# A change to a kernel

A Trainium2 kernel in raw Bass for eight cores. Each change is traced through the code before it is run; then its result is given, and at the end why.

## The inputs

From the reference program:

~~~python
D_MODEL = 1024
BATCH = 8
SEQ = 2048
DEPTH = 1
DEC_BATCH = 32
DEC_SEQ = 16
S5_GROUP = 16
S5_GROUPS = 32
S5_WIDTH = S5_GROUP * S5_GROUPS
S5_STATE = 64
LRU_WIDTH = D_MODEL
LRU_HEADS = 16
LRU_HEAD_DIM = LRU_WIDTH // LRU_HEADS
LRU_C = 8.0
CONV_W = 4
IN_COLS = 2 * S5_WIDTH + 2 * LRU_WIDTH + 2 * D_MODEL
EPS = 1e-6
DT_MIN = 1e-3
DT_MAX = 1e-1
def setup_inputs(seed: int = 0) -> dict:
    key = jax.random.key(seed)
    ks = jax.random.split(key, 32)
    f = jnp.float32
    nrm = lambda k, s, sc: sc * jax.random.normal(k, s, f)
    x_prompt = nrm(ks[0], (BATCH, SEQ, D_MODEL), 1.0)
    x_sample = nrm(ks[1], (DEC_BATCH, DEC_SEQ, D_MODEL), 1.0)
    state_s5 = nrm(ks[2], (DEPTH, DEC_BATCH, S5_GROUPS, S5_STATE, 2), 0.3)
    state_lru = nrm(ks[3], (DEPTH, DEC_BATCH, LRU_WIDTH), 0.5)
    state_conv = nrm(ks[4], (DEPTH, DEC_BATCH, CONV_W - 1, LRU_WIDTH), 1.0)
    ln_gain = 1.0 + nrm(ks[5], (DEPTH, D_MODEL), 0.05)
    w_in = nrm(ks[6], (DEPTH, D_MODEL, IN_COLS), D_MODEL ** -0.5)
    s5_lambda_re = -0.5 * jnp.exp(nrm(ks[7], (DEPTH, S5_GROUPS, S5_STATE), 0.05))
    s5_lambda_im = (math.pi * jnp.arange(S5_STATE, dtype=f)[None, None, :]
                    + nrm(ks[8], (DEPTH, S5_GROUPS, S5_STATE), 0.02))
    s5_log_dt = jax.random.uniform(ks[9], (DEPTH, S5_GROUPS), f,
                                   math.log(DT_MIN), math.log(DT_MAX))
    s5_b_re = nrm(ks[10], (DEPTH, S5_GROUPS, S5_STATE, S5_GROUP), (2.0 * S5_GROUP) ** -0.5)
    s5_b_im = nrm(ks[11], (DEPTH, S5_GROUPS, S5_STATE, S5_GROUP), (2.0 * S5_GROUP) ** -0.5)
    s5_c_re = nrm(ks[12], (DEPTH, S5_GROUPS, S5_GROUP, S5_STATE), S5_STATE ** -0.5)
    s5_c_im = nrm(ks[13], (DEPTH, S5_GROUPS, S5_GROUP, S5_STATE), S5_STATE ** -0.5)
    s5_d = nrm(ks[14], (DEPTH, S5_GROUPS, S5_GROUP), 1.0)
    w_glu = nrm(ks[15], (DEPTH, S5_WIDTH, S5_WIDTH), S5_WIDTH ** -0.5)
    b_glu = nrm(ks[16], (DEPTH, S5_WIDTH), 0.01)
    conv_w = nrm(ks[17], (DEPTH, CONV_W, LRU_WIDTH), CONV_W ** -0.5)
    conv_b = nrm(ks[18], (DEPTH, LRU_WIDTH), 0.01)
    lru_wa = nrm(ks[19], (DEPTH, LRU_HEADS, LRU_HEAD_DIM, LRU_HEAD_DIM), LRU_HEAD_DIM ** -0.5)
    lru_ba = nrm(ks[20], (DEPTH, LRU_HEADS, LRU_HEAD_DIM), 0.01)
    lru_wx = nrm(ks[21], (DEPTH, LRU_HEADS, LRU_HEAD_DIM, LRU_HEAD_DIM), LRU_HEAD_DIM ** -0.5)
    lru_bx = nrm(ks[22], (DEPTH, LRU_HEADS, LRU_HEAD_DIM), 0.01)
    a_c = jax.random.uniform(ks[23], (DEPTH, LRU_WIDTH), f, 0.9, 0.999)
    a_base = a_c ** (1.0 / LRU_C)
    lru_lambda = jnp.log(a_base) - jnp.log1p(-a_base)
    w_pa = nrm(ks[24], (DEPTH, S5_WIDTH, D_MODEL), S5_WIDTH ** -0.5)
    w_pb = nrm(ks[25], (DEPTH, LRU_WIDTH, D_MODEL), LRU_WIDTH ** -0.5)
    w_out = nrm(ks[26], (DEPTH, D_MODEL, D_MODEL), D_MODEL ** -0.5)
    final_gain = 1.0 + nrm(ks[27], (D_MODEL,), 0.05)
    return {'x_prompt': x_prompt, 'x_sample': x_sample, 'state_s5': state_s5,
            'state_lru': state_lru, 'state_conv': state_conv, 'ln_gain': ln_gain,
            'w_in': w_in, 's5_lambda_re': s5_lambda_re, 's5_lambda_im': s5_lambda_im,
            's5_log_dt': s5_log_dt, 's5_b_re': s5_b_re, 's5_b_im': s5_b_im,
            's5_c_re': s5_c_re, 's5_c_im': s5_c_im, 's5_d': s5_d, 'w_glu': w_glu,
            'b_glu': b_glu, 'conv_w': conv_w, 'conv_b': conv_b, 'lru_wa': lru_wa,
            'lru_ba': lru_ba, 'lru_wx': lru_wx, 'lru_bx': lru_bx, 'lru_lambda': lru_lambda,
            'w_pa': w_pa, 'w_pb': w_pb, 'w_out': w_out, 'final_gain': final_gain}
~~~

## The kernel

This version passes the check below. Parts that the changes do not touch are left out, as marked.

~~~python
import numpy as np
import concourse.bass as bass
import concourse.mybir as mybir
from concourse.bass_utils import run_bass_kernel_spmd
F32 = mybir.dt.float32
BF16 = mybir.dt.bfloat16
I32 = mybir.dt.int32
AF = mybir.ActivationFunctionType
ALU = mybir.AluOpType
NCORES = 8
D = 1024
NTOK = 2048 + 64
NT, HB, NU = 704, 352, 3
NC = NT // 8
NPC = 80
NBLK, NPAIR = 17, 9
RING, AHEAD = 8, 6
NXR = 12
PAD, GB = 4, 358
# ... lines 20 to 26 stand in the diff
        self.ap = ap
        self.off = off
    def take(self, shape, dt=F32):
        n = int(np.prod(shape[1:]))
        words = (n + 1) // 2 if dt == BF16 else n
        assert self.off + words <= self.ap.shape[1], (self.off, words, self.ap.shape)
        v = self.ap[:, self.off:self.off + words]
        self.off += words
        if dt != F32:
            v = v.bitcast(dt)
        if len(shape) == 3:
            v = v.rearrange("p (a b) -> p a b", b=shape[2])
        elif len(shape) == 4:
            v = v.rearrange("p (a b c) -> p a b c", b=shape[2], c=shape[3])
        return v
class Chain:
    def __init__(self, eng, sem):
        self.eng, self.sem, self.n, self.prior = eng, sem, 0, None
    def ready(self):
        if self.prior is not None:
            self.eng.wait_ge(*self.prior)
        return self.eng
    def put(self, ins, sem=None):
        if sem is None:
            self.n += 1
            ins.then_inc(self.sem, 1)
            self.prior = (self.sem, self.n)
        else:
# ... lines 55 to 105 stand in the diff
            yield "ub", j, 0
        if j > 0:
# ... lines 108 to 136 left out
def zbs(a, b):
    for n in range(a, b):
        yield "zb", n // 3, n % 3
FRONT = ("norm", "ua", "za", "zb", "ub", "merge", "out")
COLS = {"ua": 0, "za": 4, "ub": 8, "zb": 16, "ga": 24, "gb": 32, "pa": 40, "pb": 48}
def tables():
    front, side, ring = {}, {}, []
    nf = ns = 0
    for stage, k, u in plan():
        if stage in FRONT:
            front[stage, k, u] = nf
            nf += 1
        names = {"merge": ["gb", "pa", "pb"]}.get(stage, [stage])
# ... lines 150 to 156 stand in the diff
    return front, side, ring
def build_program():
    nc = bass.Bass("TRN2", target_bir_lowering=False)
    def din(name, shape, dt=F32):
        return nc.dram_tensor(name, list(shape), dt, kind="ExternalInput").ap()
# ... lines 162 to 165 left out
    def sb(name, shape, dt=F32):
        return nc.alloc_sbuf_tensor(name, list(shape), dt).ap()
    def sem(name):
        return nc.alloc_semaphore(name)
    x_all = din("x_all", [NTOK, D])
    w_in_h = din("w_in_h", [40, 128, 1024])
    w_glu_h = din("w_glu_h", [128, 4, 512])
# ... lines 173 to 177 left out
    fvec_h = din("fvec_h", [128, NFV])
    ln_h = din("ln_h", [128, D])
    fg_h = din("fg_h", [128, D])
# ... lines 181 to 189 stand in the diff
    st_halo_h = din("st_halo_h", [128, 8, 5, 3])
    st_s5_h = din("st_s5_h", [128, 2, 16, 5])
# ... lines 192 to 198 left out
    ybz_w = sb("ybz_w", [128, 8448])
    gz_w = sb("gz_w", [128, 4224])
    ring = [sb(f"ring{i}", [128, 1024], BF16) for i in range(RING)]
    wab_w = sb("wab_w", [128, 1024])
# ... lines 203 to 209 stand in the diff
    hst = sb("hst", [128, 8, 5])
    halo = sb("halo", [128, 8, 5, 3])
# ... lines 212 to 218 stand in the diff
    sza = gz_w.bitcast(BF16).rearrange("p (j t) -> p j t", j=4)
    wa_bd = wab_w[:, 0:512].bitcast(BF16).rearrange("p (a b) -> p a b", b=128)
    wx_bd = wab_w[:, 512:1024].bitcast(BF16).rearrange("p (a b) -> p a b", b=128)
    w_glu = glu_w.bitcast(BF16).rearrange("p (a b) -> p a b", b=512)
# ... lines 223 to 233 stand in the diff
    sga = [R[:, off:off + 1056].bitcast(BF16) for off in [4224 + 1056 * k for k in range(4)] + [1056 * k for k in range(4)]]
    A = Arena(R, T_off)
# ... lines 236 to 238 left out
    A = Arena(R, T_off)
# ... lines 240 to 243 left out
    xr = [A.take([128, D]) for _ in range(3)]
    fg = A.take([128, D])
# ... lines 246 to 280 stand in the diff
    cvec = A.take([128, NC])
# ... lines 282 to 287 stand in the diff
    def bc_last(ap2, n):
        return ap2.unsqueeze(2).broadcast_to([128, ap2.shape[1], n])
    def bc_mid(ap2, n):
        return ap2.unsqueeze(1).broadcast_to([128, n, ap2.shape[1]])
    def grp(ap4, two, gi):
        return ap4[two * 64:two * 64 + 64, gi, :, :].rearrange("p a b -> p (a b)")
# ... lines 294 to 297 left out
    def ss(key):
        return slot[2 + side[key] % 2]
# ... lines 300 to 315 left out
    def gated(key, u):
# ... lines 317 to 326 stand in the diff
    s_f, s_s = sem("f"), sem("s")
    s_wd = [sem(f"wd{i}") for i in range(RING)]
    s_ua, s_za, s_zb, s_ga = (sem(n) for n in ("uad", "zad", "zbd", "gad"))
    s_du = [sem(f"du{u}") for u in range(NU)]
    s_u8 = [sem(f"u8{u}") for u in range(NU)]
    s_dy = [sem(f"dy{u}") for u in range(NU)]
    s_ya = [sem(f"ya{u}") for u in range(NU)]
    s_zd, s_z1, s_v, s_spf, s_sp, s_ge, s_gsg, s_gtm, s_yg = (
        sem(n) for n in ("zd", "z1", "v", "spf", "spd", "ge", "gsgd", "gtmd", "yg"))
    s_ub, s_hp, s_cv, s_xcb, s_xcm, s_r, s_i, s_a2, s_a, s_q, s_g1, s_gg, s_gap, s_scan, s_yb, s_hst = (
        sem(n) for n in ("ubd", "hp", "cv", "xcbd", "xcmd", "r", "i", "a2d", "a", "q", "g1", "ggd", "gapd", "scan", "ybd", "hstd"))
# ... lines 338 to 341 left out
    fdone, sdone = [], []
    for stage, k, u in plan():
# ... lines 344 to 359 left out
        elif stage == "out":
            fdone.append((s_ra, k + 1))
# ... lines 362 to 368 stand in the diff
            sdone += [(s_ge, 4 * u + 2 * k + q + 1) for q in range(2)]
# ... lines 370 to 373 left out
    def sp(e):
# ... lines 375 to 377 left out
        def xload(b):
            n, r0 = rows_of(b)
# ... lines 380 to 414 stand in the diff
            elif stage == "shout":
                e.wait_ge(s_ge, 4 * u + 4)
                e.dma_start(out=d_y[u], in_=U8[u].rearrange("p a i c -> p a (i c)")).then_inc(s_dy[u], 16)
# ... lines 418 to 449 left out
    def pe(e):
# ... lines 451 to 455 left out
        def bank_cd(key):
            s = side[key]
            if s >= 2:
                e.wait_ge(*sdone[s - 2])
            return ss(key)
# ... lines 461 to 473 left out
        e.wait_ge(s_vset, 1)
        for stage, k, u in plan():
            key = (stage, k, u)
            n3 = 3 * k + u
            if stage == "norm":
                psv = bank_ab(key).bitcast(BF16).rearrange("p (b k t) -> p b k t", b=2, t=128)
                for b in range(2 * k, min(2 * k + 2, NBLK)):
# ... lines 481 to 487 stand in the diff
                    e.wait_ge(s_hT, 3 * u + 3)
                win(stage, k, u, bank_ab(key)).then_inc(s_f, 1)
            elif stage == "ga":
                win(stage, k, u, bank_cd((stage, k, u, 0))).then_inc(s_s, 1)
            elif stage == "ub":
                if n3 == 0:
                    e.wait_ge(s_pad, 1)
# ... lines 495 to 501 left out
                if u == 2:
                    for kk in range(8):
# ... lines 504 to 523 stand in the diff
                    e.wait_ge(s_u8[u], 128)
                if u == 0:
                    e.wait_ge(s_bce, 2 * k + 2)
                for q in range(2):
                    psv = bank_cd((stage, k, u, q)).rearrange("p (b x) -> p b x", b=2)[:, :, 0:HB].rearrange("p b (g r c) -> p b g r c", g=2, r=2)
                    for gl in range(4):
                        gp = 8 * k + 4 * q + gl
                        for w in range(2):
                            g = 2 * gp + w
                            for r in range(2):
                                m = e.matmul(psv[64 * w:64 * w + 64, gl // 2, gl % 2, r, :], lhsT=BcT[:, gp, r, 64 * w:64 * w + 64],
                                             rhs=U8[u][:, g % 8, g // 8, :], start=True, stop=True)
# ... lines 536 to 554 stand in the diff
                    e.wait_ge(s_glw, 16)
# ... lines 556 to 599 left out
            elif stage == "out":
# ... lines 601 to 605 left out
                for h in range(2):
                    for kk in range(8):
# ... lines 608 to 619 stand in the diff
        def squares(k):
            for b in range(2 * k, min(2 * k + 2, NBLK)):
                m, _ = rows_of(b)
                st = statA[0:m, b % 4, :]
                e.wait_ge(s_xl[b % 4], 16 * (b // 4 + 1))
                if b >= 4:
                    e.wait_ge(s_f, front["norm", b // 2 - 2, (b // 2 - 2) // 3] + 1)
                    e.wait_ge(s_xb, b - 3)
                e.activation(out=xsb[b % 4][0:m, :], in_=xt[b % 4][0:m, :], func=AF.Square, accum_out=st[:, 0:1]).then_inc(s_sq, 1)
                e.wait_ge(s_sq, b + 1)
                e.activation(out=st[:, 1:2], in_=st[:, 0:1], func=AF.Sqrt, bias=1e-6, scale=1.0 / D).then_inc(s_sd, 1)
        squares(0)
        for stage, k, u in plan():
# ... lines 633 to 635 left out
                e.wait_ge(s_f, front[key] + 1)
# ... lines 637 to 646 stand in the diff
                if k < NPAIR - 1:
                    e.copy(out=hT[:, :, r0:r0 + 256].rearrange("p k (b t) -> p b k t", b=2), in_=psv).then_inc(s_hT, 1)
                else:
# ... lines 650 to 674 stand in the diff
                    psv = ss((stage, k, u, q)).rearrange("p (b x) -> p b x", b=2)[:, :, 0:HB].rearrange("p b (g c) -> p b g c", g=4)
                    e.activation(out=U8[u][:, :, 2 * k + q, :].rearrange("p (g w) c -> p w g c", w=2), in_=psv, func=AF.Gelu_apprx_tanh).then_inc(s_ge, 1)
            elif stage == "glu":
                for q in range(4):
                    e.wait_ge(s_s, side[stage, k, u, q] + 1)
                    g = halves(ss((stage, k, u, q)))
                    e.activation(out=g, in_=g, func=AF.Tanh, bias=hv[:, 24 + q:25 + q], scale=0.5).then_inc(s_gsg, 1)
# ... lines 682 to 749 left out
    def dve(e):
        c = Chain(e, s_vs)
        def tt(out, a, b, op, to=None):
            c.put(c.ready().tensor_tensor(out=out, in0=a, in1=b, op=op), to)
        def ts(out, a, s1, op0, s2=None, op1=None):
            if op1 is None:
                c.put(c.ready().tensor_scalar(out=out, in0=a, scalar1=s1, scalar2=None, op0=op0))
            else:
                c.put(c.ready().tensor_scalar(out=out, in0=a, scalar1=s1, scalar2=s2, op0=op0, op1=op1))
        def cp(out, a):
            c.put(c.ready().tensor_copy(out=out, in_=a))
        def norm(b):
            n, _ = rows_of(b)
            st = statA[0:n, b % 4, :]
            if b == 0:
                e.wait_ge(s_ln, 16)
            e.wait_ge(s_sd, b + 1)
# ... lines 767 to 790 stand in the diff
        ts(angt, angt, 1.0 / TWO_PI, ALU.mult)
        tt(KA, bc_last(are, NK), bc_mid(kvec, 16), ALU.mult, to=s_ka)
        tt(KG, bc_last(angt, NK), bc_mid(kvec, 16), ALU.mult)
# ... lines 794 to 843 stand in the diff
        tt(zv, zv, xv, ALU.mult)
# ... lines 845 to 851 left out
        c.put(c.ready().scalar_tensor_tensor(out=pv, in0=pv, scalar=2.0, in1=yv, op0=ALU.mult, op1=ALU.add))
        ts(clam, pv, -8.0, ALU.mult)
        ts(hv[:, 0:8], fvec[:, FV_BA:FV_BA + 8], 0.5, ALU.mult)
# ... lines 855 to 912 stand in the diff
                    e.memset(R8T[:, :, 80:88:2], 0.0).then_inc(s_vs, 1)
                    e.wait_ge(s_vs, c.n + 3)
                nf = 1 if u < 2 else 5
                for q in range(2):
                    sl = slice(4 * q, 4 * q + 4)
                    psv = ss((stage, k, u, q)).rearrange("p (b x) -> p b x", b=2)[:, :, 0:HB].rearrange("p b (g r c) -> p b g r c", g=2, r=2)
                    four = lambda ap: ap[:, sl, :].rearrange("p (b g) c -> p b g c", b=2)
                    e.wait_ge(s_s, side[stage, k, u, q] + 1)
# ... lines 921 to 1062 left out
    def pool(e):
        src = {"ua": 0, "za": 4, "ub": 8, "zb": 16, "ga": 24, "gb": 32}
        def load(n):
            name, k = wl[n]
            if n >= RING:
# ... lines 1068 to 1070 left out
                else:
                    if was == "ga":
                        e.wait_ge(s_s, side[was, kw, 2, 0] + 1)
                    else:
                        e.wait_ge(s_f, front["merge" if was == "gb" else was, kw, 2] + 1)
            if name == "pa":
                e.dma_start(out=ring[n % RING][:, 0:512], in_=w_pa_h[k]).then_inc(s_wd[n % RING], 16)
            elif name == "pb":
# ... lines 1079 to 1119 stand in the diff
                n8 = place[stage, k] + AHEAD
                if RING <= n8 < len(wl):
                    load(n8)
            elif stage == "merge" and u == 2:
                for name in ("gb", "pa", "pb"):
                    n8 = place[name, k] + AHEAD
# ... lines 1126 to 1132 stand in the diff
                e.wait_ge(s_scan, k)
                e.tensor_copy(out=hst[:, k - 1, 0:1], in_=rb[(k - 1) % 2][:, 2047:2048])
                e.tensor_copy(out=hst[:, k - 1, 1:5], in_=gaps(rb[(k - 1) % 2])[:, :, 18]).then_inc(s_hst, 1)
            elif stage == "merge" and u == 2 and 3 <= k:
                if k == 3:
                    e.wait_ge(s_ma, 12)
                    for kk in range(8):
                        e.dma_start(out=w_out[:, kk, :], in_=w_out_h[:, kk, :]).then_inc(s_wo, 16)
# ... lines 1141 to 1155 left out
def _shared_layout(inp):
# ... lines 1157 to 1193 left out
    logdt = np.broadcast_to(g("s5_log_dt")[0][:, None], (32, 64))
    d["s5prm_h"] = np.ascontiguousarray(np.stack([gp_layout(lam_re), gp_layout(lam_im), gp_layout(np.ascontiguousarray(logdt))], axis=1))
# ... lines 1196 to 1207 stand in the diff
def _state_layout(inp, core):
    f = np.float32
# ... lines 1210 to 1236 left out
    R = res.results
# ... lines 1238 to 1255 left out
~~~

## The check

Each version is built for the chip and then run in the instruction-level simulator with its race detector on. The run must end, and the outputs must be finite and agree with the reference within bounds. A version can fail by a data race, a semaphore race, a deadlock, NaN or inf, wrong values, a read of memory that it has not written, or a refusal by the build. The simulator fills memory that was never written with NaN and refuses most reads of bytes that still belong to an earlier tile.

## Change 1, to the kernel above

~~~diff
--- before.py
+++ after.py
@@ -20,7 +20,7 @@
 NG = 2 * NT + 2 * GB
 NCP = NC
 TWO_PI = float(2 * np.pi)
-KZ, KI, KC, K1, K8, NK = 0, 8, 16, 24, 25, 26
+KZ, KC, K1, K8, NK = 0, 8, 8, 15, 16
 FV_CW, FV_CB, FV_BA, FV_BX, FV_LAM, FV_BG, FV_LNG, NFV = 0, 32, 40, 48, 56, 64, 68, 76
 class Arena:
     def __init__(self, ap, off=0):
@@ -55,51 +55,59 @@
             ins.then_inc(sem, 1)
             self.prior = (sem, 1)
 def plan():
-    for u in range(NU):
-        for p in range(3 * u, 3 * u + 3):
-            if p == 4:
-                yield "bct", 1, 0
-            if p == 7:
-                yield "bct", 3, 0
-            yield "norm", p, u
-        for i in range(4):
-            yield "ua", i, u
-        yield "shin", 0, u
-        if u < 2:
-            yield "bct", 2 * u, 0
-        if u > 0:
-            yield "toep", u - 1, 0
+    for p in range(3):
+        yield "norm", p, 0
+    yield "ua", 0, 0
+    yield "ua", 1, 0
+    yield "norm", 3, 1
+    yield "ua", 2, 0
+    yield "ua", 3, 0
+    yield "shin", 0, 0
+    yield "za", 0, 0
+    yield "za", 1, 0
+    yield "norm", 4, 1
+    yield "za", 2, 0
+    yield "za", 3, 0
+    yield "norm", 5, 1
+    for i in range(4):
+        yield "ua", i, 1
+    yield "shin", 0, 1
+    yield "norm", 6, 2
+    yield "norm", 7, 2
+    for q in range(4):
+        yield "bct", q, 0
+    yield "kv", 0, 0
     yield "z", 0, 0
+    for q in range(4):
+        yield "toep", q, 0
+    yield "norm", 8, 2
     for i in range(4):
-        yield "za", i, 0
-    yield "toep", 2, 0
+        yield "za", i, 1
     yield "z", 1, 0
-    yield "za", 0, 1
-    yield "za", 1, 1
-    yield "toep", 3, 0
+    for i in range(4):
+        yield "ua", i, 2
+    yield "shin", 0, 2
     yield "y", 0, 0
-    yield "z", 0, 1
-    for i in (2, 3):
-        yield "za", i, 1
     for i in range(4):
         yield "za", i, 2
+    yield "z", 0, 1
     yield "y", 1, 0
     yield "shout", 0, 0
+    yield from zbs(0, 6)
     yield "z", 1, 1
-    yield from zbs(0, 5)
     yield "y", 0, 1
+    yield from zbs(6, 10)
+    yield "glu", 0, 0
     yield "z", 0, 2
-    yield from zbs(5, 10)
     yield "y", 1, 1
     yield "shout", 0, 1
-    yield "glu", 0, 0
+    yield from zbs(10, 15)
     yield "z", 1, 2
-    yield from zbs(10, 15)
     yield "y", 0, 2
     yield from zbs(15, 20)
+    yield "glu", 0, 1
     yield "y", 1, 2
     yield "shout", 0, 2
-    yield "glu", 0, 1
     yield from zbs(20, 24)
     for j in range(9):
         if j < 8:
@@ -150,7 +158,7 @@
         for name in names:
             if name in COLS and (name, k) not in ring:
                 ring.append((name, k))
-        parts = {"bct": 1, "toep": 1, "z": 2, "y": 2, "glu": 4, "gate": 2, "ga": 1, "merge": 2}.get(stage, 0)
+        parts = {"bct": 1, "kv": 1, "toep": 1, "z": 2, "y": 2, "glu": 4, "gate": 2, "ga": 1, "merge": 2}.get(stage, 0)
         for q in range(parts):
             side[stage, k, u, q] = ns
             ns += 1
@@ -181,9 +189,8 @@
     s5prm_h = din("s5prm_h", [128, 3, 16])
     s5b_h = din("s5b_h", [128, 2, 16, 16])
     s5c_h = din("s5c_h", [128, 2, 16, 16])
-    dvec_h = din("dvec_h", [128, 32])
+    dmask_h = din("dmask_h", [128, 512])
     ident_h = din("ident_h", [128, 128])
-    tmask_h = din("tmask_h", [128, 128])
     kvec_h = din("kvec_h", [128, NK])
     cvec_h = din("cvec_h", [128, NC])
     st_h_h = din("st_h_h", [128, 8, 5])
@@ -203,7 +210,7 @@
     glu_w = sb("glu_w", [128, 1024])
     fvec = sb("fvec", [128, NFV])
     ident = sb("ident", [128, 128])
-    identb = sb("identb", [128, 128], BF16)
+    identp = sb("identp", [128, 240], BF16)
     clam = sb("clam", [128, 8])
     hv = sb("hv", [128, 32])
     R8 = sb("R8", [128, 16])
@@ -212,7 +219,7 @@
     s5st = sb("s5st", [128, 2, 16, 5])
     statA = sb("statA", [128, 4, 4])
     statB = sb("statB", [128, NXR, 4])
-    small = sb("small", [128, 400])
+    small = sb("small", [128, 364])
     R = sb("R", [128, 24512])
     slot = [nc.alloc_psum_tensor(f"slot{i}", [128, 1024], F32).ap() for i in range(4)]
     szb = ybz_w.bitcast(BF16).rearrange("p (j t) -> p j t", j=8)
@@ -223,11 +230,13 @@
     A = Arena(R)
     ua = [A.take([128, 8, 4, NC], BF16) for _ in range(NU)]
     U8 = [A.take([128, 8, 4, NC], BF16) for _ in range(NU)]
+    U8 = [U8[2], U8[0], U8[1]]
     T_off = A.off
     ZR, ZI, WR, WI, S1, S2 = (A.take([128, 8, NC]) for _ in range(6))
     Sp = [[A.take([128, 8, NC], BF16) for _ in range(2)] for _ in range(2)]
     T_end = A.off
     CC, CS, R8T = (A.take([128, 16, NC]) for _ in range(3))
+    K_off = A.off
     Toep = A.take([128, 32, 128], BF16)
     BcT = A.take([128, 16, 2, 128], BF16)
     Cc2 = A.take([128, 16, 2, 128], BF16)
@@ -246,35 +255,26 @@
     xr += [glu_w, wab_w] + [R[:, 1056 * k:1056 * k + D] for k in range(3)] + [gz_w[:, D * k:D * k + D] for k in range(4)]
     w_out = R[:, 4224:4224 + 4096].bitcast(BF16).rearrange("p (a b) -> p a b", b=1024)
     junkB = ybz_w[:, 0:512].bitcast(BF16)
-    xt = [gz_w[:, 1024 * i:1024 * i + 1024] for i in range(4)]
-    A = Arena(ybz_w)
-    xsb = [A.take([128, D], BF16) for _ in range(4)]
-    ln = A.take([128, D])
-    Gz = [[A.take([128, 4, 8, 16], BF16) for _ in range(2)], [A.take([128, 4, 8, 16], BF16)]]
-    Gz[1].append(Arena(wab_w, 672).take([128, 4, 8, 16], BF16))
-    TA2, TB2 = A.take([128, 4, 8, 16]), Arena(glu_w).take([128, 4, 8, 16])
-    Gi = [[A.take([128, 4, 8, 16]) for _ in range(2)] for _ in range(2)]
-    Cc = [[A.take([128, 4, 8, 16]) for _ in range(2)] for _ in range(2)]
+    xt = [R[:, 2816 + 1024 * i:2816 + 1024 * i + 1024] for i in range(4)]
+    ln = wab_w
     b2 = glu_w[:, 0:512].rearrange("p (r a b) -> p r a b", r=2, b=16)
     c2 = glu_w[:, 512:1024].rearrange("p (r a b) -> p r a b", r=2, b=16)
-    T1 = wab_w[:, 0:512].rearrange("p (a b) -> p a b", b=128)
-    tmask = wab_w[:, 512:640]
-    dvec = wab_w[:, 640:672]
-    U2 = R[:, 4224 + 2816:4224 + 4224]
-    A = Arena(U2)
+    A = Arena(ybz_w, 4224)
+    xsb = [A.take([128, D], BF16) for _ in range(4)]
+    TA, TB = (A.take([128, 8, 8, 16]) for _ in range(2))
+    Kv = TA.rearrange("p a b c -> p (a b c)")[:, 0:256].bitcast(BF16)
+    A = Arena(R[:, T_off:T_end])
+    Gz = [A.take([128, 16, 8, 16]) for _ in range(2)]
     PWre, PWim = (A.take([128, 16, NK]) for _ in range(2))
     Bre, Bim = (A.take([128, 16, 16]) for _ in range(2))
-    A = Arena(R[:, 2816:4224])
-    TA, TB = (A.take([128, 4, 8, 16]) for _ in range(2))
-    A = Arena(R[:, T_off:T_end])
+    dmask = A.take([128, 512])
+    A = Arena(R[:, K_off:])
     KA, KG, MAG = (A.take([128, 16, NK]) for _ in range(3))
     pNI = A.take([128, 16, NK], I32)
     pNF, pHS, PC, PS_, FRK = (A.take([128, 16, NK]) for _ in range(5))
     tb = A.take([128, 16, 16])
-    A = Arena(R[:, T_off:T_end])
-    CHT, FRC = (A.take([128, 16, NC]) for _ in range(2))
-    cNI = A.take([128, 16, NC], I32)
-    cHS = CC
+    CHT = A.take([128, 16, NC])
+    cNI, FRC, cHS = CS.bitcast(I32), CC, CC
     A = Arena(small)
     prm = A.take([128, 3, 16])
     kvec = A.take([128, NK])
@@ -282,6 +282,7 @@
     dt_, are, angt, nr, t1, t2, den, cre, cim, FRK8 = (A.take([128, 16]) for _ in range(10))
     yv, av, xv, zv, z2, pv = (A.take([128, 8]) for _ in range(6))
     lam_re, lam_im, logdt = prm[:, 0, :], prm[:, 1, :], prm[:, 2, :]
+    ncim = sb("ncim", [128, 16, 16])
     tmpR, tmpI = small[:, 0:40].rearrange("p (a b) -> p a b", b=5), small[:, 40:80].rearrange("p (a b) -> p a b", b=5)
     front, side, wl = tables()
     place = {key: n for n, key in enumerate(wl)}
@@ -317,10 +318,10 @@
         return ss(key).rearrange("p (b x) -> p b x", b=2)[:, :, 0:wide(u)]
     s_par, s_ln, s_small, s_mid = (sem(n) for n in ("par", "lnl", "smalls", "mid"))
     s_glw, s_wab = sem("glw"), sem("wab")
-    s_vs, s_dt, s_ka, s_mag, s_fr, s_hs, s_ch, s_hs2, s_av, s_xv = (
-        sem(n) for n in ("vs", "dt", "ka", "mag", "fr", "hs", "ch", "hs2", "avd", "xvd"))
-    s_pw, s_gz, s_bc, s_bce, s_pf, s_gi, s_cc, s_c2, s_tp, s_tm, s_te = (
-        sem(n) for n in ("pw", "gz", "bc", "bce", "pf", "gid", "ccd", "c2d", "tp", "tm", "te"))
+    s_vs, s_dt, s_ka, s_mag, s_fr, s_hs, s_ch, s_hs2, s_av, s_xv, s_r8 = (
+        sem(n) for n in ("vs", "dt", "ka", "mag", "fr", "hs", "ch", "hs2", "avd", "xvd", "r8d"))
+    s_pw, s_gz, s_bce, s_c2, s_nc, s_kv, s_te = (
+        sem(n) for n in ("pw", "gz", "bce", "c2d", "ncd", "kvd", "te"))
     s_vset = sem("vset")
     s_xl = [sem(f"xl{i}") for i in range(4)]
     s_sq, s_sd, s_rcp, s_xb, s_hT, s_pad = (sem(n) for n in ("sq", "sd", "rcp", "xb", "hTd", "pad"))
@@ -362,7 +363,9 @@
         elif stage == "bct":
             sdone.append((s_bce, k + 1))
         elif stage == "toep":
-            sdone.append((s_tm, k + 1))
+            sdone.append((s_te, 2 * k + 2))
+        elif stage == "kv":
+            sdone.append((s_kv, 2))
         elif stage == "z":
             sdone += [(s_zd, 2 * (2 * u + k) + q + 1) for q in range(2)]
         elif stage == "y":
@@ -380,35 +383,22 @@
             if b >= 4:
                 e.wait_ge(s_xb, b - 3)
             e.dma_start(out=xt[b % 4][0:n, :], in_=x_all[r0:r0 + n, :]).then_inc(s_xl[b % 4], 16)
-        e.dma_start(out=prm, in_=s5prm_h).then_inc(s_par, 16)
-        e.dma_start(out=kvec, in_=kvec_h).then_inc(s_par, 16)
-        e.dma_start(out=cvec, in_=cvec_h).then_inc(s_par, 16)
         xload(0)
+        e.dma_start(out=ln, in_=ln_h).then_inc(s_ln, 16)
         xload(1)
-        e.dma_start(out=b2, in_=s5b_h).then_inc(s_small, 16)
-        e.dma_start(out=c2, in_=s5c_h).then_inc(s_small, 16)
-        e.dma_start(out=ident, in_=ident_h).then_inc(s_small, 16)
-        e.dma_start(out=fvec, in_=fvec_h).then_inc(s_small, 16)
-        e.dma_start(out=ln, in_=ln_h).then_inc(s_ln, 16)
         xload(2)
         xload(3)
-        e.dma_start(out=tmask, in_=tmask_h).then_inc(s_mid, 16)
-        e.dma_start(out=dvec, in_=dvec_h).then_inc(s_mid, 16)
-        e.dma_start(out=hst, in_=st_h_h).then_inc(s_mid, 16)
-        e.dma_start(out=halo, in_=st_halo_h).then_inc(s_mid, 16)
-        e.dma_start(out=s5st, in_=st_s5_h).then_inc(s_mid, 16)
         for stage, k, u in plan():
             if stage == "norm":
-                for b in (2 * k + 4, 2 * k + 5):
-                    if b < NBLK:
+                for b in range(2 * k + 4, NBLK if k == 5 else 2 * k + 6):
+                    if k <= 5:
                         xload(b)
             elif stage == "shin":
                 e.wait_ge(s_ua, 4 * u + 4)
                 e.dma_start(out=d_u[u], in_=ua[u].rearrange("p t i c -> p t (i c)")).then_inc(s_du[u], 16)
                 e.wait_ge(s_du[u], 16)
-                if u == 2:
-                    e.wait_ge(s_gz, 8)
-                    e.wait_ge(s_cc, 8)
+                if u > 0:
+                    e.wait_ge(s_xb, NBLK)
                 for t in range(8):
                     e.dma_start(out=U8[u][16 * t:16 * t + 16].rearrange("p a i c -> p a (i c)"),
                                 in_=d_u[u].rearrange("(g h) t x -> t h g x", g=8)[t]).then_inc(s_u8[u], 16)
@@ -481,7 +471,7 @@
                     n, _ = rows_of(b)
                     e.wait_ge(s_xb, b + 1)
                     for kk in range(8):
-                        m = e.transpose(out=psv[:, b % 2, kk, 0:n], in_=xsb[b % 4][0:n, kk * 128:(kk + 1) * 128], identity=identb[0:n, 0:n])
+                        m = e.transpose(out=psv[:, b % 2, kk, 0:n], in_=xsb[b % 4][0:n, kk * 128:(kk + 1) * 128], identity=identp[0:n, 0:n])
                 m.then_inc(s_f, 1)
             elif stage in ("ua", "za", "zb"):
                 if stage == "ua" and k == 0:
@@ -504,20 +494,28 @@
                         m = e.matmul(sample_v(key)[:, :, 3:19], lhsT=w[:, kk, :], rhs=hT[:, kk, PAD + 2048:PAD + NTOK].rearrange("p (s l) -> p s l", l=16), start=kk == 0, stop=kk == 7)
                 m.then_inc(s_f, 1)
             elif stage == "bct":
-                psv = bank_cd((stage, k, u, 0))[:, 0:512].bitcast(BF16).rearrange("p (g r x) -> p g r x", g=4, r=2)
-                e.wait_ge(s_gz, 2 * k + 2)
+                psv = bank_cd((stage, k, u, 0)).rearrange("p (g r x) -> p g r x", g=4, r=2)
+                e.wait_ge(s_gz, k // 2 + 1)
                 for gi in range(4):
                     for r in range(2):
-                        m = e.transpose(out=psv[:, gi, r, :], in_=Gz[k % 2][r][:, gi, :, :].rearrange("p a b -> p (a b)"), identity=identb)
+                        m = e.transpose(out=psv[:, gi, r, :], in_=Gz[r][:, 4 * k + gi, :, :].rearrange("p a b -> p (a b)"), identity=ident)
+                m.then_inc(s_s, 1)
+            elif stage == "kv":
+                psv = bank_cd((stage, k, u, 0)).rearrange("p (w x) -> p w x", w=2)
+                e.wait_ge(s_nc, 1)
+                for gp in range(16):
+                    for w in range(2):
+                        h = slice(64 * w, 64 * w + 64)
+                        o = psv[:, w, 16 * gp:16 * gp + 16]
+                        e.matmul(o, lhsT=Gz[0][h, gp, :, :].rearrange("p a b -> p (a b)"), rhs=c2[h, 0, gp, :], start=True, stop=False)
+                        m = e.matmul(o, lhsT=Gz[1][h, gp, :, :].rearrange("p a b -> p (a b)"), rhs=ncim[h, gp, :], start=False, stop=True)
                 m.then_inc(s_s, 1)
             elif stage == "toep":
-                psv = bank_cd((stage, k, u, 0)).rearrange("p (w g x) -> p w g x", w=2, g=4)
-                e.wait_ge(s_gi, 2 * k + 2)
-                e.wait_ge(s_cc, 2 * k + 2)
-                for w in range(2):
-                    for gi in range(4):
-                        e.matmul(psv[:, w, gi, :], lhsT=grp(Gi[k % 2][0], w, gi), rhs=grp(Cc[k % 2][0], w, gi), start=True, stop=False)
-                        m = e.matmul(psv[:, w, gi, :], lhsT=grp(Gi[k % 2][1], w, gi), rhs=grp(Cc[k % 2][1], w, gi), start=False, stop=True)
+                out = bank_cd((stage, k, u, 0))
+                e.wait_ge(s_kv, 2)
+                for h in range(2):
+                    lag = 16 * (7 - 2 * k - h)
+                    m = e.matmul(out[:, 512 * h:512 * h + 512], lhsT=identp[:, lag:lag + 128], rhs=Kv, start=True, stop=True)
                 m.then_inc(s_s, 1)
             elif stage == "z":
                 if k == 0:
@@ -536,19 +534,21 @@
                     m.then_inc(s_s, 1)
             elif stage == "y":
                 if u == 0:
-                    e.wait_ge(s_te, 2 * k + 2)
-                    e.wait_ge(s_c2, 4 * k + 4)
+                    e.wait_ge(s_te, 8)
+                    e.wait_ge(s_c2, 4)
                 e.wait_ge(s_sp, 2 * u + k + 1)
                 for q in range(2):
                     psv = bank_cd((stage, k, u, q)).rearrange("p (b x) -> p b x", b=2)[:, :, 0:HB].rearrange("p b (g c) -> p b g c", g=4)
                     i = 2 * k + q
-                    for gl in range(4):
-                        for w in range(2):
-                            g = 8 * i + 2 * gl + w
-                            gp, h = 4 * i + gl, slice(64 * w, 64 * w + 64)
-                            e.matmul(psv[:, w, gl, :], lhsT=Toep[:, g, :], rhs=U8[u][:, g % 8, g // 8, :], start=True, stop=False)
-                            e.matmul(psv[:, w, gl, :], lhsT=Cc2[h, gp, 0, :], rhs=Sp[k][0][h, 4 * q + gl, :], start=False, stop=False)
-                            m = e.matmul(psv[:, w, gl, :], lhsT=Cc2[h, gp, 1, :], rhs=Sp[k][1][h, 4 * q + gl, :], start=False, stop=True)
+                    for term in range(3):
+                        for gl in range(4):
+                            for w in range(2):
+                                g = 8 * i + 2 * gl + w
+                                gp, h = 4 * i + gl, slice(64 * w, 64 * w + 64)
+                                if term == 0:
+                                    m = e.matmul(psv[:, w, gl, :], lhsT=Toep[:, 16 * w + gp, :], rhs=U8[u][:, g % 8, g // 8, :], start=gl == 0, stop=False)
+                                else:
+                                    m = e.matmul(psv[:, w, gl, :], lhsT=Cc2[h, gp, term - 1, :], rhs=Sp[k][term - 1][h, 4 * q + gl, :], start=False, stop=term == 2 and gl == 3)
                     m.then_inc(s_s, 1)
             elif stage == "glu":
                 if u == 0:
@@ -608,12 +608,21 @@
                         m = e.matmul(out[0:n, 512 * h:512 * h + 512], lhsT=mT[:, kk, r0:r0 + n], rhs=w_out[:, kk, 512 * h:512 * h + 512], start=kk == 0, stop=kk == 7)
                 m.then_inc(s_f, 1)
     def act(e):
-        e.wait_ge(s_par, 48)
+        e.dma_start(out=prm, in_=s5prm_h).then_inc(s_par, 16)
+        e.dma_start(out=kvec, in_=kvec_h).then_inc(s_par, 16)
+        e.dma_start(out=fvec, in_=fvec_h).then_inc(s_small, 16)
+        e.dma_start(out=b2, in_=s5b_h).then_inc(s_small, 16)
+        e.dma_start(out=ident, in_=ident_h).then_inc(s_small, 16)
+        e.dma_start(out=cvec, in_=cvec_h).then_inc(s_mid, 16)
+        e.dma_start(out=c2, in_=s5c_h).then_inc(s_mid, 16)
+        e.dma_start(out=dmask, in_=dmask_h).then_inc(s_mid, 16)
+        e.dma_start(out=hst, in_=st_h_h).then_inc(s_mid, 16)
+        e.dma_start(out=halo, in_=st_halo_h).then_inc(s_mid, 16)
+        e.dma_start(out=s5st, in_=st_s5_h).then_inc(s_mid, 16)
+        e.wait_ge(s_par, 32)
         e.activation(out=dt_, in_=logdt, func=AF.Exp).then_inc(s_dt, 1)
         e.wait_ge(s_ka, 1)
         e.activation(out=MAG, in_=KA, func=AF.Exp).then_inc(s_mag, 1)
-        e.wait_ge(s_av, 1)
-        e.activation(out=xv, in_=av, func=AF.Exp, scale=-1.0).then_inc(s_xv, 1)
         e.wait_ge(s_fr, 1)
         e.activation(out=PS_, in_=FRK, func=AF.Sin, scale=TWO_PI).then_inc(s_hs, 1)
         e.activation(out=pHS, in_=FRK, func=AF.Sin, scale=TWO_PI / 2).then_inc(s_hs, 1)
@@ -637,10 +646,19 @@
             if stage == "norm":
                 if k + 1 < NPAIR:
                     squares(k + 1)
-                if k == 3:
+                if k == 4:
                     e.wait_ge(s_ch, 1)
                     e.activation(out=CS, in_=FRC, func=AF.Sin, scale=TWO_PI).then_inc(s_hs2, 1)
+                    e.wait_ge(s_hs2, 1)
                     e.activation(out=cHS, in_=FRC, func=AF.Sin, scale=TWO_PI / 2).then_inc(s_hs2, 1)
+                    e.wait_ge(s_hs2, 2)
+                    e.activation(out=cHS, in_=cHS, func=AF.Square).then_inc(s_hs2, 1)
+                    e.wait_ge(s_hs2, 3)
+                    e.activation(out=CC, in_=cHS, func=AF.Identity, scale=-2.0, bias=1.0).then_inc(s_hs2, 1)
+                    e.wait_ge(s_r8, 1)
+                    e.copy(out=R8T[:, :, 1:NC], in_=bc_last(R8, NC - 1)).then_inc(s_hs2, 1)
+                    e.wait_ge(s_mid, 96)
+                    e.activation(out=ncim, in_=c2[:, 1, :, :], func=AF.Identity, scale=-1.0).then_inc(s_nc, 1)
                 e.wait_ge(s_f, front[key] + 1)
                 r0 = PAD + 256 * k
                 psv = fs(key).bitcast(BF16).rearrange("p (b k t) -> p b k t", b=2, t=128)
@@ -650,25 +668,27 @@
                     e.copy(out=hT[:, :, r0:r0 + 64], in_=psv[:, 0, :, 0:64]).then_inc(s_hT, 1)
             elif stage == "ua":
                 if u == 2:
-                    e.wait_ge(s_gz, 8)
+                    e.wait_ge(s_xb, NBLK)
                 e.copy(out=ua[u][:, :, k, :].rearrange("p t (b c) -> p b t c", b=2),
                        in_=halves(fs(key)).rearrange("p b (c t) -> p b t c", t=8)).then_inc(s_ua, 1)
             elif stage == "za":
                 e.activation(out=unit(sza[:, k, :], u).rearrange("p (t b c) -> p b t c", t=8, b=2),
                              in_=halves(fs(key)).rearrange("p b (c t) -> p b t c", t=8), func=AF.Silu).then_inc(s_za, 1)
             elif stage == "zb":
-                if n == 0:
-                    e.wait_ge(s_te, 4)
-                    e.wait_ge(s_cc, 8)
+                if n == 12:
+                    e.wait_ge(s_s, side["toep", 3, 0, 0] + 1)
                 e.activation(out=two(unit(szb[:, k, :], u)), in_=halves(fs(key)), func=AF.Silu).then_inc(s_zb, 1)
+            elif stage == "kv":
+                e.wait_ge(s_av, 1)
+                e.activation(out=xv, in_=av, func=AF.Exp, scale=-1.0).then_inc(s_xv, 1)
             elif stage == "bct":
                 e.wait_ge(s_s, side[stage, k, u, 0] + 1)
-                e.copy(out=BcT[:, 4 * k:4 * k + 4, :, :].rearrange("p a r x -> p (a r x)"),
-                       in_=ss((stage, k, u, 0))[:, 0:512].bitcast(BF16)).then_inc(s_bce, 1)
+                e.copy(out=BcT[:, 4 * k:4 * k + 4, :, :].rearrange("p a r x -> p (a r x)"), in_=ss((stage, k, u, 0))).then_inc(s_bce, 1)
             elif stage == "toep":
-                e.wait_ge(s_cc, 2 * k + 2)
-                for r in range(2):
-                    e.copy(out=Cc2[:, 4 * k:4 * k + 4, r, :], in_=Cc[k % 2][r].rearrange("p g a b -> p g (a b)")).then_inc(s_c2, 1)
+                e.wait_ge(s_s, side[stage, k, u, 0] + 1)
+                for h in range(2):
+                    t = 2 * k + h
+                    e.copy(out=Toep[:, :, 16 * t:16 * t + 16], in_=ss((stage, k, u, 0))[:, 512 * h:512 * h + 512].rearrange("p (g x) -> p g x", x=16)).then_inc(s_te, 1)
             elif stage == "y":
                 for q in range(2):
                     e.wait_ge(s_s, side[stage, k, u, q] + 1)
@@ -767,24 +787,22 @@
             e.reciprocal(out=st[:, 2:3], in_=st[:, 1:2]).then_inc(s_rcp, 1)
             e.wait_ge(s_rcp, b + 1)
             e.scalar_tensor_tensor(out=xsb[b % 4][0:n, :], in0=xt[b % 4][0:n, :], scalar=st[:, 2:3], in1=ln[0:n, :], op0=ALU.mult, op1=ALU.mult).then_inc(s_xb, 1)
-        def gz(q):
+        def family(half, k0, Xre, Xim):
+            G = slice(8 * half, 8 * half + 8)
             def pw(p):
-                return p[:, 4 * q:4 * q + 4, KZ:KZ + 8].unsqueeze(3).broadcast_to([128, 4, 8, 16])
+                return p[:, G, k0:k0 + 8].unsqueeze(3).broadcast_to([128, 8, 8, 16])
             def bb(x):
-                return x[:, 4 * q:4 * q + 4, :].unsqueeze(2).broadcast_to([128, 4, 8, 16])
-            if q >= 2:
-                e.wait_ge(s_s, side["bct", q - 2, 0, 0] + 1)
-            tt(TA, pw(PWre), bb(Bre), ALU.mult)
-            tt(TB, pw(PWim), bb(Bim), ALU.mult)
-            c.put(c.ready().tensor_tensor(out=Gz[q % 2][0], in0=TA, in1=TB, op=ALU.subtract), None)
-            c.ready().wait_ge(s_vs, c.n)
-            tt(TA, pw(PWre), bb(Bim), ALU.mult)
-            tt(TB, pw(PWim), bb(Bre), ALU.mult)
-            c.ready().tensor_tensor(out=Gz[q % 2][1], in0=TA, in1=TB, op=ALU.add).then_inc(s_gz, 1)
-            e.wait_ge(s_gz, 2 * q + 1)
-            e.tensor_copy(out=nr[:, 0:1], in_=nr[:, 1:2]).then_inc(s_gz, 1)
-            c.prior = (s_gz, 2 * q + 2)
+                return x[:, G, :].unsqueeze(2).broadcast_to([128, 8, 8, 16])
+            tt(TA, pw(PWre), bb(Xre), ALU.mult)
+            tt(TB, pw(PWim), bb(Xim), ALU.mult)
+            yield G
+            tt(TA, pw(PWre), bb(Xim), ALU.mult)
+            tt(TB, pw(PWim), bb(Xre), ALU.mult)
+            yield G
+        flat = lambda ap: ap.rearrange("p a b c -> p a (b c)")
         e.memset(hT[:, :, 0:PAD], 0.0).then_inc(s_pad, 1)
+        e.memset(identp[:, 128:240], 0.0).then_inc(s_pad, 1)
+        e.memset(R8T[:, :, 0:1], 0.0).then_inc(s_pad, 1)
         e.wait_ge(s_dt, 1)
         tt(are, lam_re, dt_, ALU.mult)
         tt(angt, lam_im, dt_, ALU.mult)
@@ -794,50 +812,79 @@
         cp(pNI, KG)
         cp(pNF, pNI)
         tt(FRK, KG, pNF, ALU.subtract, to=s_fr)
-        e.wait_ge(s_small, 64)
-        lamv = fvec[:, FV_LAM:FV_LAM + 8]
-        ts(yv, lamv, -1.0, ALU.mult)
-        tt(av, yv, lamv, ALU.max, to=s_av)
-        c.put(c.ready().tensor_copy(out=identb, in_=ident), s_vset)
+        e.wait_ge(s_small, 48)
+        c.put(c.ready().tensor_copy(out=identp[:, 0:128], in_=ident), s_vset)
         cp(FRK8, FRK[:, :, K8])
         tt(nr, lam_re, lam_re, ALU.mult)
         tt(t2, lam_im, lam_im, ALU.mult)
         tt(den, nr, t2, ALU.add)
         c.put(c.ready().reciprocal(out=den, in_=den))
+        norm(0)
         e.wait_ge(s_mag, 1)
-        cp(R8, MAG[:, :, K8])
+        c.put(c.ready().tensor_copy(out=R8, in_=MAG[:, :, K8]), s_r8)
         e.wait_ge(s_hs, 2)
         tt(PWim, MAG, PS_, ALU.mult)
         tt(pHS, pHS, pHS, ALU.mult)
         ts(PC, pHS, -2.0, ALU.mult, 1.0, ALU.add)
         tt(PWre, MAG, PC, ALU.mult)
+        norm(1)
         lbim = PWim[:, :, K1]
         ts(nr, PWre[:, :, K1], -1.0, ALU.add)
         tt(t1, nr, lam_re, ALU.mult)
         tt(t2, lbim, lam_im, ALU.mult)
         tt(t1, t1, t2, ALU.add)
+        norm(2)
         tt(cre, t1, den, ALU.mult)
         tt(t1, lbim, lam_re, ALU.mult)
         tt(t2, nr, lam_im, ALU.mult)
         tt(t1, t1, t2, ALU.subtract)
         tt(cim, t1, den, ALU.mult)
+        norm(3)
         bre, bim = b2[:, 0, :, :], b2[:, 1, :, :]
         tt(Bre, bc_last(cre, 16), bre, ALU.mult)
         tt(tb, bc_last(cim, 16), bim, ALU.mult)
         tt(Bre, Bre, tb, ALU.subtract)
+        norm(4)
         tt(Bim, bc_last(cre, 16), bim, ALU.mult)
         tt(tb, bc_last(cim, 16), bre, ALU.mult)
-        tt(Bim, Bim, tb, ALU.add, to=s_pw)
-        norm(0)
-        norm(1)
+        tt(Bim, Bim, tb, ALU.add)
+        norm(5)
+        e.wait_ge(s_mid, 96)
         tt(CHT, bc_last(FRK8, NC), bc_mid(cvec, 16), ALU.mult)
+        norm(6)
         cp(cNI, CHT)
         cp(FRC, cNI)
-        norm(2)
+        norm(7)
         tt(FRC, CHT, FRC, ALU.subtract, to=s_ch)
-        norm(3)
-        norm(4)
-        norm(5)
+        for half in range(2):
+            norm(8 + 4 * half)
+            for r, G in enumerate(family(half, KZ, Bre, Bim)):
+                m = c.ready().tensor_tensor(out=flat(Gz[r][:, G]), in0=flat(TA), in1=flat(TB), op=ALU.add if r else ALU.subtract)
+                if r:
+                    m.then_inc(s_gz, 1)
+                    c.prior = (s_gz, half + 1)
+                else:
+                    c.put(m)
+                norm(9 + 4 * half + r)
+            norm(11 + 4 * half)
+        norm(16)
+        lamv = fvec[:, FV_LAM:FV_LAM + 8]
+        ts(yv, lamv, -1.0, ALU.mult)
+        tt(av, yv, lamv, ALU.max, to=s_av)
+        for half in range(2):
+            for r, G in enumerate(family(half, KC, c2[:, 0, :, :], c2[:, 1, :, :])):
+                o = Cc2[:, G, r, :]
+                if r == 0:
+                    m = c.ready().tensor_tensor(out=o, in0=flat(TA), in1=flat(TB), op=ALU.subtract)
+                else:
+                    m = c.ready().scalar_tensor_tensor(out=o, in0=flat(TA), scalar=-1.0, in1=flat(TB), op0=ALU.mult, op1=ALU.subtract)
+                m.then_inc(s_c2, 1)
+                c.prior = (s_c2, 2 * half + r + 1)
+        c.ready()
+        e.wait_ge(s_s, side["kv", 0, 0, 0] + 1)
+        for w in range(2):
+            psv = ss(("kv", 0, 0, 0)).rearrange("p (w x) -> p w x", w=2)[:, w, 0:256]
+            e.tensor_tensor(out=Kv[:, 256 * w:256 * w + 256], in0=psv, in1=dmask[:, 256 * w:256 * w + 256], op=ALU.add).then_inc(s_kv, 1)
         e.wait_ge(s_xv, 1)
         ts(zv, xv, 2.0, ALU.add)
         c.put(c.ready().reciprocal(out=zv, in_=zv))
@@ -855,58 +902,21 @@
         ts(hv[:, 8:16], fvec[:, FV_BX:FV_BX + 8], 0.5, ALU.mult)
         ts(hv[:, 16:24], clam, 0.5, ALU.mult)
         ts(hv[:, 24:28], fvec[:, FV_BG:FV_BG + 4], 0.5, ALU.mult)
-        gz(0)
-        norm(6)
-        norm(7)
-        gz(1)
-        norm(8)
-        norm(9)
-        norm(10)
-        norm(11)
-        e.wait_ge(s_hs2, 2)
-        tt(cHS, cHS, cHS, ALU.mult)
-        ts(CC, cHS, -2.0, ALU.mult, 1.0, ALU.add)
-        cp(R8T, bc_last(R8, NC))
-        c.put(c.ready().memset(R8T[:, :, 0:1], 0.0))
-        gz(2)
-        norm(12)
-        norm(13)
-        gz(3)
-        norm(14)
-        norm(15)
-        norm(16)
         c.ready()
+        e.wait_ge(s_hs2, 5)
         for stage, k, u in plan():
             key = (stage, k, u)
             n = 3 * k + u
-            if stage == "toep":
-                e.wait_ge(s_s, side[stage, k, u, 0] + 1)
-                if k == 0:
-                    e.wait_ge(s_mid, 80)
-                psv = ss((stage, k, u, 0)).rearrange("p (w g x) -> p w g x", w=2, g=4)
-                for w in range(2):
-                    if k + w > 0:
-                        e.wait_ge(s_te, 2 * k + w)
-                    m = e.tensor_tensor(out=T1, in0=psv[:, w, :, :], in1=tmask.unsqueeze(1).broadcast_to([128, 4, 128]), op=ALU.mult)
-                    if w == 0:
-                        m.then_inc(s_pf, 1)
-                        e.wait_ge(s_pf, k + 1)
-                    else:
-                        m.then_inc(s_tm, 1)
-                        e.wait_ge(s_tm, k + 1)
-                    for gi in range(4):
-                        g = 2 * (4 * k + gi) + w
-                        m = e.scalar_tensor_tensor(out=Toep[:, g, :], in0=ident, scalar=dvec[:, g:g + 1], in1=T1[:, gi, :], op0=ALU.mult, op1=ALU.add)
-                    m.then_inc(s_te, 1)
-            elif stage == "z":
+            if stage == "z" and (k, u) == (0, 0):
+                for q in range(4):
+                    e.wait_ge(s_s, side["bct", q, 0, 0] + 1)
+            if stage == "z":
                 v = 2 * u + k
                 G = slice(8 * k, 8 * k + 8)
                 cc, cs, r8 = CC[:, G, :], CS[:, G, :], R8T[:, G, :]
                 fl = lambda ap: ap.rearrange("p a c -> p (a c)")
                 if v > 0:
                     e.wait_ge(s_sp, v)
-                if v == 0:
-                    e.wait_ge(s_mid, 80)
                 if v == 4:
                     for tab in (CC, CS):
                         e.tensor_copy(out=tab[:, :, 80:88].rearrange("p a (s c) -> p a s c", c=2), in_=tab[:, :, 0:2].unsqueeze(2).broadcast_to([128, 16, 4, 2])).then_inc(s_vs, 1)
@@ -1079,41 +1089,11 @@
                 e.dma_start(out=ring[n % RING], in_=w_pb_h[k]).then_inc(s_wd[n % RING], 16)
             else:
                 e.dma_start(out=ring[n % RING], in_=w_in_h[src[name] + k]).then_inc(s_wd[n % RING], 16)
-        def family(q, k0, Xre, Xim, O, done):
-            def pw(p):
-                return p[:, 4 * q:4 * q + 4, k0:k0 + 8].unsqueeze(3).broadcast_to([128, 4, 8, 16])
-            def bb(x):
-                return x[:, 4 * q:4 * q + 4, :].unsqueeze(2).broadcast_to([128, 4, 8, 16])
-            if q >= 2:
-                e.wait_ge(s_s, side["toep", q - 2, 0, 0] + 1)
-                e.wait_ge(s_c2, 2 * q - 2)
-            neg = done is s_cc
-            for im in range(2):
-                e.tensor_tensor(out=TA2, in0=pw(PWre), in1=bb(Xim if im else Xre), op=ALU.mult).then_inc(s_fam, 1)
-                e.tensor_tensor(out=TB2, in0=pw(PWim), in1=bb(Xre if im else Xim), op=ALU.mult).then_inc(s_fam, 1)
-                fam[0] += 2
-                e.wait_ge(s_fam, fam[0])
-                if im and neg:
-                    e.tensor_scalar(out=TA2, in0=TA2, scalar1=-1.0, scalar2=None, op0=ALU.mult).then_inc(s_fam, 1)
-                    fam[0] += 1
-                    e.wait_ge(s_fam, fam[0])
-                op = ALU.add if im and not neg else ALU.subtract
-                e.tensor_tensor(out=O[im], in0=TA2, in1=TB2, op=op).then_inc(done, 1)
-                e.wait_ge(done, 2 * q + im + 1)
-        fam = [0]
-        s_fam = sem("fam")
         for n in range(4):
             load(n)
-        e.wait_ge(s_pw, 1)
-        family(0, KI, Bre, Bim, Gi[0], s_gi)
         e.wait_ge(s_xb, 4)
         for n in range(4, RING):
             load(n)
-        family(0, KC, c2[:, 0, :, :], c2[:, 1, :, :], Cc[0], s_cc)
-        for q in range(1, 4):
-            family(q, KI, Bre, Bim, Gi[q % 2], s_gi)
-            family(q, KC, c2[:, 0, :, :], c2[:, 1, :, :], Cc[q % 2], s_cc)
-        e.dma_start(out=w_glu, in_=w_glu_h).then_inc(s_glw, 16)
         for stage, k, u in plan():
             n = 3 * k + u
             if stage in COLS and u == 2:
@@ -1126,7 +1106,10 @@
                     if RING <= n8 < len(wl):
                         load(n8)
             if stage == "z" and u == 1 and k == 0:
-                e.wait_ge(s_te, 8)
+                e.wait_ge(s_c2, 4)
+                e.wait_ge(s_kv, 2)
+                e.dma_start(out=w_glu, in_=w_glu_h).then_inc(s_glw, 16)
+                e.wait_ge(s_xb, NBLK)
                 e.dma_start(out=wa_bd, in_=wa_h).then_inc(s_wab, 16)
                 e.dma_start(out=wx_bd, in_=wx_h).then_inc(s_wab, 16)
             elif stage == "rec" and k > 0:
@@ -1196,12 +1179,13 @@
     d["s5b_h"] = np.ascontiguousarray(np.stack([gp_layout(g("s5_b_re")[0]), gp_layout(g("s5_b_im")[0])], axis=1))
     cT = lambda c: gp_layout(np.ascontiguousarray(c.transpose(0, 2, 1)))
     d["s5c_h"] = np.ascontiguousarray(np.stack([cT(g("s5_c_re")[0]), cT(g("s5_c_im")[0])], axis=1))
-    dd = g("s5_d")[0]
-    d["dvec_h"] = np.ascontiguousarray(np.tile(dd.T, (8, 1)))
+    dd = g("s5_d")[0].reshape(16, 2, 16)
+    dm = np.zeros((8, 16, 2, 16, 16), f)
+    for ch in range(16):
+        dm[7, ch, :, :, ch] = dd[:, :, ch].T
+    d["dmask_h"] = np.ascontiguousarray(dm.reshape(128, 512))
     d["ident_h"] = np.eye(128, dtype=f)
-    tl = np.arange(128) // 16
-    d["tmask_h"] = (tl[None, :] >= tl[:, None]).astype(f)
-    kv = np.concatenate([np.arange(7, -1, -1), -np.arange(1, 9), np.arange(1, 9), [1], [8]]).astype(f)
+    kv = np.concatenate([np.arange(7, -1, -1), np.arange(1, 9)]).astype(f)
     d["kvec_h"] = np.ascontiguousarray(np.broadcast_to(kv[None, :], (128, NK)))
     d["cvec_h"] = np.ascontiguousarray(np.broadcast_to(np.arange(1, NCP + 1, dtype=f)[None, :], (128, NCP)))
     return d
~~~

### Trace

1. Hunks in order.
   - Power table cut to 16 columns (KZ, KC, K1=8, K8=15).
   - `plan()` reordered, with a new `kv` stage taking one side slot.
   - `dvec`/`tmask` become `dmask`; `identb` becomes `identp` [128,240]; `small` is 364.
   - `U8` is permuted; `xt`, `ln`, `xsb`, `TA/TB`, `Gz`, `PW*`, `CHT`, `FRC` move; `Kv` and `ncim` are new.
   - Semaphores `s_r8, s_nc, s_kv` are added, and `s_tm, s_pf, s_gi, s_cc, s_bc, s_tp, s_pw` (reused name kept) are regrouped.
   - SP loads and shin waits change. PE changes bct (fp32), kv, toep (shifted identity) and y (term-major).
   - ACT issues the parameter DMAs and builds CC, CS and R8T. DVE builds Gz, Cc2 and Kv. Pool loses its families.
   - Host tables follow.

2. Arena bounds. ua and U8 take 6*1408 = 8448 = `T_off`. The T area is 6*704 + 4*352 = 5632, so `T_end` = 14080; CC/CS/R8T take it to `K_off` = 18304. Toep+BcT+Cc2 is 6144, ending at 24448 of 24512. The overlay is Gz 4096 + PW 512 + B 512 + dmask 512 = 5632, an exact fit. `small`: 48+16+88+160+48 = 360 of 364. In ybz_w: 4224+2048+2048 = 8320 of 8448.

3. SBUF total in printed tensors, in words: 8448+4224+4096+1024+1024+24512 = 43328. Small tensors: fvec 76, ident 128, identp 120, clam 8, hv 32, R8 16, hst 40, halo 120, s5st 160, statA 16, statB 48, small 364, ncim 256 = 1384. hT's declaration is left out; at PAD+NTOK columns it is 8464. The sum is 53176 words = 212704 bytes against about 208 KiB. Net growth is 56-36+256 = 276 words. It fits on that reading, narrowly, and hidden allocations leave a small doubt.

4. xt occupies R 2816..6912, over ua[2] (2816..4224), U8[1] (4224..5632) and U8[2] (5632..7040). U8[0] is 7040..8448, clear. Can a late x block be overwritten? ACT's ua u=2 waits `s_xb, NBLK`, and SP's shin for u>0 waits the same. All loads are issued by norm 5 (`range(14, 17)`), which precedes shin(0,1), so the wait can be met.

5. Deadlock through the norms. DVE norm(0) needs squares(0), which follows ACT's Sin pair, which needs `s_fr`, issued before norm(0). Middle: norm(8) needs squares(4) at ACT norm 3. PE reaches norm 3 after ua 0,1, which need `s_hT` 3, blocks 0..5. ACT norm 4 waits `s_ch`, which DVE raises after norm(7), needing squares(3). Last: norm(16) needs squares(8) at ACT norm 7, whose b=16 wants norm 6 transposed and `s_xb` 13. SP load 16 wants `s_xb` 13, load 12 wants 9; shin(0,0) between them wants only `s_ua` 4. No cycle appears.

6. Side slots: bct 0..3, kv 4, z(0,0) 5,6, toep 7..10. kv waits `s_bce` 3. z q1 shares slot 2 with kv and waits `s_kv` 2. toep 0 waits `s_zd` 1. DVE reaches z(0,0) only after `s_xv`, which ACT gives at kv after `s_av`, raised before Cc2. z and y stay u-major, so the `sdone` numbers keep increasing.

7. Early temporaries under Toep/BcT. FRK, tb and CHT lie at K offsets 2048..3968, under BcT. ACT writes BcT after the bct transpose, which needs `s_gz`, after CHT's last DVE read. KA..PS_ lie under Toep, written after `s_kv`. Cc2 at 4096 lies past them all.

8. T overlay. Z temporaries overwrite Gz, read by PE in bct and kv. DVE waits the four bct values before z(0,0), and waited for kv before Kv. dmask and PW are read by DVE alone, and the last `c.ready()` before z waits on a later DVE instruction.

9. CC/CS. cNI is CS and FRC is CC. After `s_ch`, ACT writes CS from CC, then transforms CC in place, each step waiting on `s_hs2` 1, 2, 3. DVE waits `s_hs2, 5` before z. R8T column 0 comes from the DVE memset, columns 1..87 from ACT after `s_r8`. The Trainium skill warns that the DRAIN after every DVE op does not make a same-engine read-after-write safe; here the memset is followed by a long run of DVE instructions whose completions are waited on, and the VectorE queue is strict FIFO. PE's read of `identp[:,128:240]` comes after `s_kv`, a much later DVE completion.

10. Toeplitz numbers. Kv row (s,h) holds lag 7-s: Gz_re·c_re + Gz_im·(-c_im). For t, lag = 16(7-t) shifts row s to s+7-t, giving K of t-s, and the zero columns supply t<s. t=0 uses columns 112..239, in bounds. dmask sits at s=7, lag 0, with (w, gp) order matching `Kv[:, 256*w+16*gp+o]`. Toep is indexed `16*w+gp`, agreeing with y. Cc2's second part is (-TA)-TB, the old sign.

11. kv PSUM: w=0 writes bank 0 from rows 0..63, w=1 bank 1 from rows 64..127; each start/stop pair closes before that bank's next start. No two row tiles share a bank.

12. y: does `start=gl == 0` lose columns? The Trainium skill's PSUM page says a first_mm clears the whole bank's bits, and later flagless matmuls overwrite where clear. In bank w, gl=0 clears; gl=1..3 overwrite disjoint 88-column ranges; terms 1 and 2 accumulate. `stop` only on the last has no data effect by the same page. Correct.

13. ybz_w reuse. zb n<12 stays in words 0..4224. n==12 waits for toep 3's `s_s`, covering Kv; norm 8 precedes it on ACT. glu_w reload waits `s_c2` 4 and `s_kv` 2, covering c2's DVE, PE and ACT readers. wab reload waits `s_xb` 17, covering ln.

14. DMA counts: s_par 2 transfers = 32; s_small 3 = 48; s_mid 6 = 96, all matching printed waits. Whether an omitted line still waits on an old count cannot be seen. `fvec`, b2 and ident are covered by 48; c2 for PE by `s_nc`.

15. Ring: ua0-3, za0-3, zb0... zb0 loads at ua(2,2), before its use; zb5 at za(3,2); zb6 at zb(0,2). Operand shapes keep three free dimensions.

16. Forecast: no printed line yields a fault. The riskiest access is the U8/ua[2] overlay on xt, closed by `e.wait_ge(s_xb, NBLK)`; the residual doubt is the SBUF total and the omitted waits. The version should pass.

Verdict before the run: it passes the check (chance of passing: 77 in 100).

### Result

The version passed the check. It also gave the right result on a Trainium2 chip.

## Why change 1 passed

A near version deadlocked:

~~~text
DeadlockException: Deadlock detected!
simulate(): machine quiescent with 5 timeline(s) still parked — deadlock:
  Core 0: ACT waits for SP, SP waits for DVE, DVE waits for ACT.
  Core 0: ACT is stuck at I-4566 (EventSemaphore, just before kernel.py:637): xl0 (Sem125) is 64 and must be >= 80. SP I-99 (DMACopy, kernel.py:385) would add 16, but comes 10 instructions after I-89, where SP is stuck.
  Core 0: SP is stuck at I-89 (EventSemaphore, just before kernel.py:403): xb (Sem132) is 16 and must be >= 17. DVE I-5384 (TensorScalarPtr, kernel.py:789) would add 1, but comes 3 instructions after I-5381, where DVE is stuck.
[cut]
~~~

From that version to this one:

~~~diff
--- before.py
+++ after.py
@@ -391,6 +391,6 @@
         for stage, k, u in plan():
             if stage == "norm":
-                for b in (2 * k + 4, 2 * k + 5):
-                    if b < NBLK:
+                for b in range(2 * k + 4, NBLK if k == 5 else 2 * k + 6):
+                    if k <= 5:
                         xload(b)
             elif stage == "shin":
@@ -547,7 +547,7 @@
                                 gp, h = 4 * i + gl, slice(64 * w, 64 * w + 64)
                                 if term == 0:
-                                    m = e.matmul(psv[:, w, gl, :], lhsT=Toep[:, 16 * w + gp, :], rhs=U8[u][:, g % 8, g // 8, :], start=True, stop=False)
+                                    m = e.matmul(psv[:, w, gl, :], lhsT=Toep[:, 16 * w + gp, :], rhs=U8[u][:, g % 8, g // 8, :], start=gl == 0, stop=False)
                                 else:
-                                    m = e.matmul(psv[:, w, gl, :], lhsT=Cc2[h, gp, term - 1, :], rhs=Sp[k][term - 1][h, 4 * q + gl, :], start=False, stop=term == 2)
+                                    m = e.matmul(psv[:, w, gl, :], lhsT=Cc2[h, gp, term - 1, :], rhs=Sp[k][term - 1][h, 4 * q + gl, :], start=False, stop=term == 2 and gl == 3)
                     m.then_inc(s_s, 1)
             elif stage == "glu":
@@ -660,7 +660,4 @@
                     e.wait_ge(s_mid, 96)
                     e.activation(out=ncim, in_=c2[:, 1, :, :], func=AF.Identity, scale=-1.0).then_inc(s_nc, 1)
-                if k == 8:
-                    e.wait_ge(s_av, 1)
-                    e.activation(out=xv, in_=av, func=AF.Exp, scale=-1.0).then_inc(s_xv, 1)
                 e.wait_ge(s_f, front[key] + 1)
                 r0 = PAD + 256 * k
@@ -682,4 +679,7 @@
                     e.wait_ge(s_s, side["toep", 3, 0, 0] + 1)
                 e.activation(out=two(unit(szb[:, k, :], u)), in_=halves(fs(key)), func=AF.Silu).then_inc(s_zb, 1)
+            elif stage == "kv":
+                e.wait_ge(s_av, 1)
+                e.activation(out=xv, in_=av, func=AF.Exp, scale=-1.0).then_inc(s_xv, 1)
             elif stage == "bct":
                 e.wait_ge(s_s, side[stage, k, u, 0] + 1)
~~~

The tightest place is the staging overlay. `xt` now occupies words 2816 to 6912 of `R`, over `ua[2]` and the permuted `U8[1]` and `U8[2]`, so shin for `u > 0` waits `e.wait_ge(s_xb, NBLK)`, all 17 blocks normalised. The rule comes from the code: SP runs in program order, so every x load must be issued before that wait.

`range(2 * k + 4, NBLK if k == 5 else 2 * k + 6)` issues blocks 14, 15 and 16 at norm 5, which `plan()` yields before `"shin", 0, 1`. The near version issued block 16 only at norm 6, after that shin. Its message shows this: SP stuck with `xb` at 16 of 17, ACT wanting `xl0` at 80 (block 16, 16 * 5) and holding 64, and SP's I-99 load lying 10 instructions after I-89.

Two further edits guard later places (a version with only the load fix was not run). With `start=True` on every `gl`, term-major order would let each start clear the written bits of earlier columns in the bank, by the Trainium skill's PSUM page; `start=gl == 0` avoids that. Had `xv` stayed at norm 8, likely DVE would wait `s_xv` before `z`, toep would wait `s_zd`, and ACT would wait toep before norm 8; placing it at `kv` breaks that loop.

The trace in hindsight. The forecast was right. Step 4 decided it: all loads issue by norm 5, ahead of shin(0,1), so the `s_xb` wait can be met. Step 12 closed the other risk, the single start per bank.

Step 5 is false in "shin(0,0) between them": `plan()` places it before norm 4, hence before loads 12 and 16, and after loads 10 and 11 of norm 3. Its "wants only `s_ua` 4" is also false: shin(0,0) waits `s_du[u], 16` too. Step 1 is false in calling `s_tm, s_pf, s_gi, s_cc, s_bc, s_tp, s_pw` regrouped: the diff deletes the first six and keeps only the declaration of `s_pw`. None of these changes the outcome.

Step 6 stated the facts that break the `s_xv` loop without testing the alternative. Step 3 rested partly on the left-out `hT` declaration, and step 14 left omitted waits open; the passing check settles both doubts.

To carry over. When a reused buffer makes one queue wait for a total count, check that this queue issues every load feeding that count before the wait, down to the odd last block.
